# A change to a kernel

A Trainium2 kernel in Tile. Each change is traced through the code before it is run; then its result is given, and at the end why.

## The inputs

From the reference program:

~~~python
D_MODEL = 1024
BATCH = 1
SEQ = 1024
DEPTH = 1
CHUNK = 64
N_LEFT_CHUNKS = 8
HEAD_DIM = 64
N_HEADS_A = 8
N_HEADS_B = 8
WIDTH_A = N_HEADS_A * HEAD_DIM
WIDTH_B = N_HEADS_B * HEAD_DIM
MIX_WIDTH = WIDTH_A + WIDTH_B
MAX_REL = 128
Q_BLOCK = 128
D_FF = 2816
CONV_WIDTH = 3
EPS = 1e-6
NEG_INF = -1e30
kernel_name = "hybrid_chunked_stickbreaking_convffn"
_drawn_inputs = setup_inputs
def setup_inputs(seed: int = 0) -> dict:
    key = jax.random.key(seed)
    ks = jax.random.split(key, 16)
    f32 = jnp.float32
    x = jax.random.normal(ks[0], (BATCH, SEQ, D_MODEL), f32)
    norm1_g = 1.0 + 0.02 * jax.random.normal(ks[1], (DEPTH, D_MODEL), f32)
    w_in = jax.random.normal(ks[2], (DEPTH, D_MODEL, 3 * MIX_WIDTH), f32) * D_MODEL ** -0.5
    rel_bias = 0.1 * jax.random.normal(ks[3], (DEPTH, N_HEADS_A, 2 * MAX_REL + 1), f32)
    norm_a_g = 1.0 + 0.02 * jax.random.normal(ks[4], (DEPTH, WIDTH_A), f32)
    norm_b_g = 1.0 + 0.02 * jax.random.normal(ks[5], (DEPTH, WIDTH_B), f32)
    w_out = jax.random.normal(ks[6], (DEPTH, MIX_WIDTH, D_MODEL), f32) * MIX_WIDTH ** -0.5
    norm2_g = 1.0 + 0.02 * jax.random.normal(ks[7], (DEPTH, D_MODEL), f32)
    w_ffn_in = jax.random.normal(ks[8], (DEPTH, D_MODEL, 2 * D_FF), f32) * D_MODEL ** -0.5
    conv_w = jax.random.normal(ks[9], (DEPTH, CONV_WIDTH, 2 * D_FF), f32) * CONV_WIDTH ** -0.5
    conv_b = 0.01 * jax.random.normal(ks[10], (DEPTH, 2 * D_FF), f32)
    w_ffn_out = jax.random.normal(ks[11], (DEPTH, D_FF, D_MODEL), f32) * D_FF ** -0.5
    final_g = 1.0 + 0.02 * jax.random.normal(ks[12], (D_MODEL,), f32)
    return {"x": x, "norm1_g": norm1_g, "w_in": w_in, "rel_bias": rel_bias,
            "norm_a_g": norm_a_g, "norm_b_g": norm_b_g, "w_out": w_out,
            "norm2_g": norm2_g, "w_ffn_in": w_ffn_in, "conv_w": conv_w,
            "conv_b": conv_b, "w_ffn_out": w_ffn_out, "final_g": final_g}
def setup_inputs(seed=0):
    import zlib
    import numpy as np
    out = dict(_drawn_inputs(seed))
    spreads = {}
    factors = {'norm_a_g': 5.319, 'norm_b_g': 5.129, 'norm2_g': 5.023, 'conv_b': 8.0, 'final_g': 2.887}
    for name, (base, spread) in spreads.items():
        noise = np.random.default_rng([zlib.crc32(name.encode()), seed]).standard_normal(out[name].shape)
        drawn = base * np.exp(spread * noise) if base else spread * noise
        out[name] = __import__('jax').numpy.asarray(drawn.astype(out[name].dtype))
    for name, factor in factors.items():
        out[name] = (out[name] * factor).astype(out[name].dtype)
    return out
~~~

## The kernel

This version passes the check below. Parts that the changes do not touch are left out, as marked.

~~~python
from collections import deque
from contextlib import ExitStack, contextmanager
import concourse.bass as bass
import concourse.tile as tile
from concourse import mybir
from concourse._compat import with_exitstack
from concourse.masks import make_identity, make_lower_triangular
F32 = mybir.dt.float32
F32R = mybir.dt.float32r
BF16 = mybir.dt.bfloat16
AF = mybir.ActivationFunctionType
ALU = mybir.AluOpType
AX = mybir.AxisListType
P = 128
T = 1024
D = 1024
KT = 8
G = 2
GW = 512
# ... lines 20 to 25 left out
POOL_I = (0, 3, 6)
T_SLOTS = {
    "t2": ("s0", "s1", "s2", "s3"), "t3": ("s11", "s6", "h1", "l1"), "t4": ("h2", "l2", "x4", "x5"),
}
CHUNKS = (range(5), range(5, 10))
# ... lines 31 to 40 stand in the diff
EARLY = 2
ROW_STEP = 7
PATIENCE = 4
WARM = 10
TAIL_A = (6, 8, 4)
X2_TAGS = ("h1", "l1", "h2", "l2", "x4", "x5", "h0", "l0")
LATE_W = ("wo6", "wo7")
# ... lines 48 to 50 left out
def r32(ap):
    return ap.bitcast(F32)
@with_exitstack
def tile_hybrid_block(
    ctx: ExitStack,
    tc: tile.TileContext,
    xT: bass.AP,
    x_rows: bass.AP,
    consts: bass.AP,
# ... lines 60 to 65 stand in the diff
    outT: bass.AP,
):
    nc = tc.nc
    V, S, PE, GP = nc.vector, nc.scalar, nc.tensor, nc.gpsimd
    cp = ctx.enter_context(tc.tile_pool(name="cp", bufs=1))
    wp = ctx.enter_context(tc.tile_pool(name="wp", bufs=2))
    ps = ctx.enter_context(tc.tile_pool(name="ps", bufs=2, space=bass.MemoryType.PSUM))
    dp = ctx.enter_context(tc.tile_pool(name="dp", bufs=1, space=bass.MemoryType.DRAM))
    pools = {}
    @contextmanager
    def stage(name):
        with tc.tile_pool(
            name=f"{name}p", bufs=2, space=bass.MemoryType.PSUM, reuse_waits="tile"
        ) as pools["psum"]:
            with tc.tile_pool(name=f"{name}s", bufs=2, reuse_waits="tile") as pools["sbuf"]:
                yield
    def big(name):
        return pools["psum"].tile([P, 2 * GW], F32, tag="big", name=name)
# ... lines 84 to 87 left out
    def pj(name):
        return ps.tile([P, GW], F32, tag="pj", name=name)
# ... lines 90 to 102 left out
        (eng or V).tensor_tensor(out=out, in0=a, in1=r32(b), op=ALU.subtract)
    def split(hi, lo, src, eng=None):
        S.copy(hi, src)
        sub(lo, src, hi, eng)
    def weights(src, name, pool=wp, tags=("wh", "wl"), eng=None, raw=None, lo_eng=None, bufs=None):
        if raw is None:
            raw = wp.tile([P, D], F32, tag="wr", name=f"{name}_r", bufs=1)
        if src is not None:
            (eng or nc.sync).dma_start(raw, src)
        hi = pool.tile([P, D], F32R, tag=tags[0], name=f"{name}_h", bufs=bufs)
        lo = pool.tile([P, D], F32R, tag=tags[1], name=f"{name}_l", bufs=bufs)
        split(hi, lo, raw, lo_eng)
        return hi, lo
    def rows(g):
        return slice(g * GW, (g + 1) * GW)
    def mm3(outs, wh, wl, sl, mh, ml, first, last, groups=(0, 1)):
        for i, (w, t) in enumerate(((wh, mh), (wh, ml), (wl, mh))):
            for o, g in zip(outs, groups):
                PE.matmul(
                    o, w[:, sl], t[:, rows(g)],
                    start=first and i == 0, stop=last and i == 2,
                )
    def cols(k):
        return slice(k * P, (k + 1) * P)
    def root(r, sums, width):
        S.activation(r, sums, AF.Sqrt, bias=eps, scale=1.0 / width)
# ... lines 129 to 140 left out
    def across(ob, rn, c0, c1):
        for c in range(c0, c1):
            PE.transpose(ob[:, cols(c - c0)], rn[:, c : c + 1].to_broadcast([P, P]), ident)
    def spread(rn, c0, c1, rb, name):
        ob = med(f"{name}_rb")[:, : (c1 - c0) * P]
        across(ob, rn, c0, c1)
        S.copy(rb, ob)
    def hpair(k, name, tags=None):
        th, tl = tags or (f"h{k}", f"l{k}")
        return one(th, f"{name}h{k}", F32R), one(tl, f"{name}l{k}", F32R)
    rn1 = one("rn1", "rn1", shape=(P, 8))
    rn2 = one("rn2", "rn2", shape=(P, 8))
    rn3 = one("rn3", "rn3", shape=(P, 8))
    with tc.tile_pool(name="kp", bufs=2) as kp:
        def work(tag, name, dt=F32):
            return pools["sbuf"].tile([P, 2 * GW], dt, tag=tag, name=name)
        def half_work(tag, name, dt=F32, bufs=4):
            return pools["sbuf"].tile([P, GW], dt, tag=tag, name=name, bufs=bufs)
        def slot(k, name, dt=F32):
            return one(f"x{k}", name, dt, pool=cp if k < 8 else kp) if k < 8 else kp.tile(
                [P, T], dt, tag=f"x{k}", name=name, bufs=1
            )
        pe_order = tc.manual_schedule(engines={PE.engine})
# ... lines 164 to 166 left out
        zero = kp.tile([P, 2 * GW], BF16, tag="tmp", name="zero", bufs=3)
        V.memset(zero, 0.0)
        Y = [med("v_y0"), med("v_y1"), pj("v_y2"), pj("v_y3")]
        for n in range(WARM):
            PE.matmul(Y[n % 4], zero[:, :P], zero[:, :GW], start=True, stop=True)
        halves = (slice(0, GW), slice(GW, T))
        lo, hi = halves
        loads_order = tc.manual_schedule(engines={nc.sync.engine})
# ... lines 175 to 180 stand in the diff
        def plus(out, a, b, eng):
            eng.tensor_tensor(out=out, in0=a, in1=b, op=ALU.add)
        def scale_minus(out, a, scale, b):
            V.scalar_tensor_tensor(
                out=out, in0=a, scalar=scale, in1=b, op0=ALU.mult, op1=ALU.subtract
            )
        hh, hl, pre = [], [], []
        for k in range(KT):
# ... lines 189 to 195 stand in the diff
            def area(*tiles):
                return [t[:, r] for t in tiles for r in halves]
            def own(tag, dt=F32R, shape=(P, T)):
                return pools["sbuf"].tile(list(shape), dt, tag=tag, name=f"v_{tag}", bufs=1)
            w_areas = (
                (area(own("r0"), own("r1")), area(own("r2"), own("r3"))),
                tuple(
                    area(*(wp.tile([P, D], F32R, tag=t, name=f"v_{t}{i}") for i in range(2)))
                    for t in ("wh", "wl")
                ),
            )
            t_high = [
                area(*(kp.tile([P, T], F32R, tag="v", name=f"th{n}{i}", bufs=4) for i in range(2)))
                for n in range(2)
            ]
            t_low = area(own("l0"), own("l1"))
            t2_low = area(wp.tile([P, D], F32R, tag="wr", name="t2l", bufs=1)) + [
                kp.tile([P, GW], F32R, tag="eb", name=f"t2l{i}") for i in range(2)
            ]
            row = area(kp.tile([P, D], F32, tag="rb", name="row", bufs=1))
            ms = own("ms", F32, (P, 2 * KT))
            def bring(t, src, r):
# ... lines 218 to 241 left out
            def sums(p, k):
# ... lines 243 to 249 left out
                elif p == 3:
                    minus(w[:, lo], w[:, lo], u[:, lo], V)
                elif p == 4:
                    scale_minus(b[:, lo], b[:, lo], g1(4 + k), b[:, hi])
            def factors(p, k):
                a, b, u, w = xin[k], xin[4 + k], wv[k], wv[4 + k]
                high, low = w_areas[(1, 2, 5, 6, 7, 3, 4).index(p) % 2]
                src_w = {
                    1: u[:, lo], 2: w[:, lo], 5: u[:, hi], 6: u[:, lo], 7: u[:, hi], 3: w[:, lo],
                    4: w[:, hi],
                }[p]
                right = {
                    1: (hh[k][:, lo], hl[k][:, lo], None),
                    2: (hh[4 + k][:, lo], hl[4 + k][:, lo], None),
                    5: (t_high[0][k], t_low[k], a[:, hi]),
                    6: (t_high[1][k], t2_low[k], b[:, hi]),
                    7: (t_high[0][k], t_low[k], a[:, hi]),
                    3: (hh[4 + k][:, hi], hl[4 + k][:, hi], None),
                    4: (t_high[1][k], t_low[k], b[:, lo]),
                }[p]
                return right, (high[k], low[k], src_w)
# ... lines 271 to 288 stand in the diff
                    for j in range(4):
                        S.copy(Y[j], X[j])
                elif p == 2:
                    c11.extend(staged("c11"))
                    for j in range(4):
                        S.copy(c11[j], X[j])
                elif p == 6:
                    for j in range(4):
                        S.copy(u2[j], Y[j])
                elif p == 3:
                    for j in range(4):
                        plus(u2[j], u2[j], X[j], V)
            def give(ts, group, half, src=None):
                for j, t in enumerate(ts):
                    S.activation(
                        t, (src or ts)[j], AF.Copy, scale=rn1[:, 4 * half + j : 4 * half + j + 1]
                    )
                    o = (4 * half + j) * GW
                    nc.sync.dma_start(v_d[group][:P, o : o + GW], t)
                    if o and not group:
                        nc.sync.dma_start(v_d[0][P:, o - GW : o], t[:1, :])
            def extra(n):
                i = n - ROW_STEP
                if 0 <= i < 16:
                    S.activation(row[i % 2], row[i % 2], AF.Square, accum_out=ms[:, i : i + 1])
                    if i < 14:
                        bring_row(i + 2)
# ... lines 316 to 323 stand in the diff
                if steps[n] == (3, 3):
# ... lines 325 to 342 stand in the diff
            def s1(k):
                plus(wv[k][:, hi], wv[k][:, hi], wv[4 + k][:, hi], V)
            def begin(n):
                if n == -1:
                    for i in range(6):
                        parts(*steps[i])
                    for k in range(2):
                        enter(k, hi)
                        minus(xin[k][:, hi], xin[k][:, hi], xin[k][:, lo], V)
                if n == 3:
                    for k in range(2, 4):
                        enter(k, hi)
                        minus(xin[k][:, hi], xin[k][:, hi], xin[k][:, lo], V)
                    for k in range(2):
                        parts(2, 2 + k)
                        t1(2 * k)
                        t1(2 * k + 1)
                        s1(k)
                    for k in range(2):
                        parts(5, k)
                        s1(2 + k)
                if n == 7:
                    for k in range(2):
                        parts(5, 2 + k)
                    for k in range(4):
                        enter(4 + k, hi)
                        if k < 2:
                            sums(6, k)
                    parts(6, 0)
            begin(-1)
            for n, (p, k) in enumerate(steps):
                bank = X if p in (1, 2, 5, 3) else Y
                (th, tl, _), (wh, wl, _) = factors(p, k)
                for j in range(4):
                    for i, (t, w) in enumerate(((th, wh), (tl, wh), (th, wl))):
                        PE.matmul(
                            bank[j], t[:, cols(j)], w, start=p in (1, 5) and k == 0 and i == 0,
                            stop=k == 3 and i == 2, skip_group_check=True,
# ... lines 381 to 383 left out
                begin(n)
                if n >= 8:
                    if n + 6 < len(steps):
                        sums(*steps[n + 6])
# ... lines 388 to 395 stand in the diff
                self.due = 0.0
                self.after = [a for a in after if a]
                self.begun = self.done = False
        class Flow:
            def __init__(self):
                self.now, self.free, self.chains = 0.0, dict.fromkeys("VSGDL", 0.0), []
            def add(self, *ops, after=(), behind=None, slack=0.0):
                c = Chain(ops, self.now + LAG + slack, after, behind, slack)
                self.chains.append(c)
                return c
            def start(self, c):
                if c.behind and not c.behind.begun or not all(a.done for a in c.after):
                    return None
                ready = max([c.t] + [a.t for a in c.after])
                return max([ready] + [self.free[e] for e in c.ops[0][0]]), ready + c.due
            def step(self, limit=float("inf")):
                best = None
                for c in self.chains:
                    t = self.start(c)
                    if t is not None and t[0] <= limit and (best is None or t < best[0]):
# ... lines 416 to 424 left out
                c.t = t + busy + (wait if engines != "D" or not c.ops or c.ops[0][0] != "D" else 0)
# ... lines 426 to 430 left out
            def work(self, us):
                self.now += us
                while self.step(self.now):
                    pass
            def emit(self, *chains):
                for c in chains:
                    while not c.done:
                        if not self.step():
                            raise RuntimeError("a chain waits for what never comes")
# ... lines 440 to 445 left out
        flow = Flow()
        def on_v(n, do, own="V"):
            return own, n / 960 + 0.075, 0.09, do
# ... lines 449 to 452 left out
        def load(kb, do, us=2.2):
            return "D", kb / 260, us, do
        class Ring:
            def __init__(self, n):
                self.users, self.last = deque([None] * n), None
            def chain(self, *ops, after=(), then=(), slack=SLACK):
                head = flow.add(ops[0], after=[self.users[0], *after], behind=self.last)
                rest = flow.add(*ops[1:], after=[head, *then], slack=slack)
                head.due = rest.due = DUE
                self.users.popleft()
                self.users.append(rest)
                self.last = head
                return head, rest
        class Banks:
            def __init__(self, make, wait):
                self.make, self.wait, self.users = make, wait, deque([[], []])
            def free(self):
                return all(c.done and c.t <= flow.now for c in self.users[0])
            def get(self, name):
                self.wait(*self.users.popleft())
                mine = []
                self.users.append(mine)
                return self.make(name), mine
        fs = Ring(3)
        pjs = Banks(pj, flow.need)
# ... lines 478 to 484 stand in the diff
        def load_next(after):
            if w_list:
                src, name = w_list.pop()
                t = {}
                def begin():
                    t["r"] = wp.tile([P, D], F32, tag="wr", name=f"{name}_r", bufs=1)
                    nc.sync.dma_start(t["r"], src)
                w_next[:] = name, t, flow.add(load(512, begin), after=after)
        def fetch(queue=w_ready, pool=wp, tags=("wh", "wl"), bufs=None):
            if not w_next:
                return
            if (w_next[0] in LATE_W) != (queue is w_late):
                w_missed.append(1)
                return
            name, t, loaded = w_next
            w_next.clear()
            def high():
                t["h"] = pool.tile([P, D], F32R, tag=tags[0], name=f"{name}_h", bufs=bufs)
                S.copy(t["h"], t["r"])
            def low():
                t["l"] = pool.tile([P, D], F32R, tag=tags[1], name=f"{name}_l", bufs=bufs)
                sub(t["l"], t["r"], t["h"], V if name == LATE_W[1] else GP)
            rest = on_v(D, low, "VL") if name == LATE_W[1] else on_g(D, low)
            c = flow.add(on_s(D, high), rest, after=[loaded], slack=SLACK)
            c.due = DUE
            queue.append((t, c))
            load_next([c])
        load_next([])
        def take(queue=w_ready):
            t, c = queue.popleft()
# ... lines 515 to 521 stand in the diff
        A, B = slice(0, 64), slice(64, 128)
# ... lines 523 to 539 stand in the diff
                        on_v(GW, lambda: sub(qa[B, r], t["f"][A, :], qa[A, r]), "VL"),
# ... lines 541 to 546 stand in the diff
                    move(r, qb, qa, B, A),
                    low_rows(qb, B, B),
                    low_rows(qa, A, B),
                )
            for g in range(G):
                yield half(g)
        def stack_k(n, outs):
            s = 6 * (n % 2)
            ka, kb = slot(s + 2, f"ka{n}", F32R), slot(s + 3, f"kb{n}", F32R)
            la, lb = slot(s + 4, f"la{n}", F32R), slot(s + 5, f"lb{n}", F32R)
            qk_of[n] += [ka, kb, la, lb]
            def half(g):
                t, r = {}, rows(g)
                project = on_v(GW, lambda: scaled(outs[g], g, 1.0, f"k{n}", t))
                if n == 0:
                    parts = ((ka, la, A, A), (kb, lb, B, B), (ka, la, B, A), (kb, lb, A, B))
                    return fs.chain(project, *[
                        on_s(GW, lambda x=x, h=h, s=s: S.copy(x[h, r], t["f"][s, :]))
                        for x, _, h, s in parts
                    ], *[
                        on_v(GW, lambda x=x, y=y, h=h, s=s: sub(y[h, r], t["f"][s, :], x[h, r]), "VL")
                        for x, y, h, s in parts
                    ])
                head, rest = fs.chain(
                    project,
                    on_g(230, lambda: GP.tensor_copy(ka[:, r], t["f"])),
                    on_v(GW, lambda: sub(la[:, r], t["f"], ka[:, r]), "VL"),
                )
                rest = flow.add(
                    move(r, kb, ka, B, B), move(r, kb, ka, B, A), move(r, lb, la, B, B),
                    move(r, lb, la, B, A), move(r, ka, ka, A, B), move(r, la, la, A, B),
                    after=[rest],
                )
# ... lines 580 to 624 stand in the diff
            mine[g].append(first)
            qk_chains[n].append(rest)
        def load_v(n):
            src = v_d[n // 4].rearrange("p (t n c) -> p t n c", n=4, c=P)[:, :, n % 4, :]
            def whole(name):
                t = kp.tile([P, T], F32, tag="v", name=name, bufs=4)
                return t, t.rearrange("p (t c) -> p t c", c=P)
            if n >= 4:
                v_of[n], o = whole(f"v{n}")
                v_chains[n] = [flow.add(load(512, lambda: nc.sync.dma_start(o, src), 4.0))]
# ... lines 635 to 638 left out
            def bring():
                nc.sync.dma_start(o, src[:P])
                nc.sync.dma_start(nxt, src[1:])
            v_chains[n] = [flow.add(
                load(1024, bring, 5.0),
                on_v(T, lambda: V.tensor_tensor(out=d, in0=v, in1=d, op=ALU.subtract), "VL"),
            )]
        HS = (A, B)
        class BlockB:
# ... lines 648 to 651 left out
            def scores(self, h):
# ... lines 653 to 655 left out
                z, mine = bigs.get(f"z{self.nm}_{h}")
                w = nk * P
                at, parts = {
                    1: (P, ((0, 2 * P, -P),)), 5: (192, ((192, 320, 0), (GW, 320, 320))),
                }.get(nk, (0, ((0, GW, 0), (GW, w - GW, GW)) if nk > 4 else ((0, w, 0),)))
                for o, n, k0 in parts:
                    ks = slice(i * P + k0, i * P + k0 + n)
# ... lines 663 to 683 left out
            def turn(self, h, mate):
# ... lines 685 to 687 left out
                else:
                    self.at[h] = pools["sbuf"].tile(
                        [P, T + P], F32, tag="pt", name=f"t{self.nm}_{h}"
                    )
                for b0 in range(0, self.nk, 4):
                    tp, mine = meds.get(f"tp{self.nm}_{h}_{b0}")
# ... lines 694 to 726 left out
        class BlockA:
# ... lines 728 to 732 left out
            def scores(self, h):
# ... lines 734 to 737 left out
                s, mine = bigs.get(f"s{nm}")
# ... lines 739 to 755 left out
                st = kp.tile([P, 4], F32, tag="st", name=f"st{nm}", bufs=4)
# ... lines 757 to 787 left out
            def turn(self, h):
# ... lines 789 to 796 left out
                for name, c0, parts in turns:
                    tp, mine = meds.get(f"tp{nm}_{name}")
# ... lines 799 to 820 left out
        def flow_totals(sums, name, out, extra=()):
            o, mine = meds.get(f"{name}_ms")
# ... lines 823 to 841 left out
        def flow_spread(rn, g, rb, name):
            ob, mine = meds.get(f"{name}_rb")
# ... lines 844 to 847 left out
        def prepare_b(g):
            r = rows(g)
            for i in range(4, 8):
                if g == 0:
                    yh[i], yl[i] = hpair(i, "y")
                def begin(i=i):
                    for t, x in zip(spill[i - 4], (yh[i], yl[i])):
                        nc.sync.dma_start(r32(x[:, r]), t[:, r])
                yb_chains[i, g] = flow.add(load(512, begin), after=[spilled[i - 4]])
        def out_part(wh, wl, base, d, g, name):
            o, mine = pjs.get(f"{name}_{d}_{g}")
# ... lines 859 to 872 left out
            rb, rb_chains = rb_of[base]
            scaled = flow.add(
# ... lines 875 to 877 left out
            x2_chains[d, g] = flow.add(
                on_v(GW, lambda: V.tensor_tensor(out=x, in0=x, in1=o, op=ALU.add)),
                after=[scaled, x2_chains[d]],
            )
            mine.append(x2_chains[d, g])
            yield 0.68
        def load_x2(d):
            x2[d] = one(X2_TAGS[d], f"x2_{d}")
            x2_chains[d] = flow.add(load(512, lambda: nc.sync.dma_start(x2[d], xT[d])))
        def out_b(dps):
            for dp in dps:
                wh, wl = take()
                ds = (2 * dp, 2 * dp + 1)
                for d in ds:
                    if d not in x2:
                        load_x2(d)
                for g in range(G):
# ... lines 895 to 916 stand in the diff
        flow.drain()
        start.__exit__(None, None, None)
# ... lines 919 to 925 stand in the diff
            yield from out_b(range(EARLY, 4))
        fill = filler()
        done = [0.0]
        def run(amount):
            done[0] -= amount
            while done[0] < 0:
                c = next(fill, None)
                if c is None:
# ... lines 934 to 936 left out
        def ready(*chains):
            for c in chains:
                while not c.done or c.t > flow.now + 0.3:
                    us = next(fill, None)
                    if us is None:
                        break
# ... lines 943 to 954 left out
        spill = [
            [dp.tile([P, T], F32, tag=f"s{n}{i}", name=f"spill{n}_{i}") for i in range(2)]
# ... lines 957 to 960 left out
        def finish_b(n, y):
            gain, parts = c1(C_GY + 4 + n), []
            def half(r):
                t = {}
                def tile_(i):
                    t[i] = kp.tile([P, GW], F32R, tag="tmp", name=f"yb{n}_{i}_{r.start}", bufs=3)
                    return t[i]
                def low():
# ... lines 969 to 972 left out
                def keep(i):
                    return load(256, lambda: nc.sync.dma_start(spill[n][i][:, r], r32(t[i])))
# ... lines 975 to 984 left out
        with stage("b"):
# ... lines 986 to 995 left out
            for b in range(len(items) + 3):
# ... lines 997 to 1011 left out
                if ending:
# ... lines 1013 to 1016 left out
                    yy, mine = meds.get(f"y{pair[0].nm}")
# ... lines 1018 to 1020 left out
                    def copy(y=yb_of[n], yy=yy, i0=i0, i1=i1):
                        V.tensor_copy(
                            y.rearrange("p (c t) -> p c t", t=P)[:, i0 : i1 + 1 : i1 - i0, :],
                            yy[:, : 2 * P].rearrange("p (c t) -> p c t", t=P),
                        )
# ... lines 1026 to 1051 left out
        def collect(p, i, yy, mine):
            r, ops = rows(i // 4), []
            def copy():
                if i % 4 == 1:
                    yq_of[p] = kp.tile([P, GW], F32, tag="sq", name=f"yq{p}_{i}", bufs=1)
                V.tensor_copy(yq_of[p][:, (i % 4 - 1) * P : (i % 4 + 1) * P], yy[:, : 2 * P])
# ... lines 1058 to 1071 left out
            def low():
# ... lines 1073 to 1084 left out
        for b in range(len(blocks) + 2):
# ... lines 1086 to 1118 left out
            for h in range(2):
# ... lines 1120 to 1122 left out
                if ending and h == 0 and ending.i % 2:
# ... lines 1124 to 1127 left out
                    yy, mine = meds.get(f"yy{ending.p}_{ending.i}")
# ... lines 1129 to 1136 left out
        for _ in range(TAIL_A[0]):
            next(fill, None)
        while w_next[0] not in LATE_W:
            next(fill)
        fetch(w_late, kp, ("x8", "x9"), 1)
        for _ in w_missed:
# ... lines 1143 to 1147 left out
        rba = kp.tile([P, T], F32, tag="rb", name="rba", bufs=1)
        for _ in range(TAIL_A[1]):
# ... lines 1150 to 1157 left out
        for _ in fill:
            pass
        while w_next[0] not in LATE_W:
# ... lines 1161 to 1164 left out
        def x2_part(x2, d, r, accs, pool, name, sq=None):
            own = KT - len(accs)
# ... lines 1167 to 1202 left out
            up_w[ct] = [wp.tile([P, D], F32R, tag=t, name=f"up{ct}_{t}") for t in ("wh", "wl")]
# ... lines 1204 to 1208 left out
                at1 = wp.tile([P, 2 * GW], F32, tag="wr", name="n2_at1", bufs=1)
# ... lines 1210 to 1233 left out
    with stage("ffn"):
        fp = pools["sbuf"]
        def at(slot, name, dt=F32):
            pool = wp if slot == "wr" else fp if slot[0] == "s" else cp
            return pool.tile([P, T], dt, tag=slot, name=name, bufs=1)
        def minus(out, a, b, eng):
            eng.tensor_tensor(out=out, in0=a, in1=b, op=ALU.subtract)
        def plus(out, a, b, eng):
            eng.tensor_tensor(out=out, in0=a, in1=b, op=ALU.add)
        def piece(src, name, eng=None):
# ... lines 1244 to 1264 left out
                self.w = [wp.tile([P, D], F32R, tag=t, name=f"up{self.f}{t}") for t in ("wh", "wl")]
# ... lines 1266 to 1322 left out
        def product(o, f, left, what, start=True):
# ... lines 1324 to 1552 left out
        def high(src, name):
# ... lines 1554 to 1557 left out
            else:
                if (n - RING) % 2 == 0:
                    halves_of[0] = [
                        wp.tile([P, D], F32R, tag=t, name=f"{name}{t}") for t in ("wh", "wl")
# ... lines 1562 to 1598 left out
        dn_p, x2n, u2n, bank = {}, [None] * KT, [], {}
# ... lines 1600 to 1618 left out
        ready = iter([(i, p) for _, i, p in entries])
        steps = {}
# ... lines 1621 to 1633 left out
        waiting = []
        def freed(i, p):
            if p < 5:
                free = {5: (1, 0), 6: (3, 2)}.get(i, ())
# ... lines 1638 to 1655 left out
        def last_down(chunk, x2):
# ... lines 1657 to 1663 left out
            def final(c0, c_end):
                sl = slice(c0 * P, c_end * P)
                last = accs[: {3: 1, 6: 2, 8: 4}[c_end]]
# ... lines 1667 to 1671 left out
                rb = fp.tile([P, GW], F32, tag="eb", name=f"n3_{c0}_rbs", bufs=1)[:, :n]
# ... lines 1673 to 1692 left out
            for c0, c_end in LAST:
                sl = slice(c0 * P, c_end * P)
                for d in range(KT):
# ... lines 1696 to 1704 left out
                    last = accs[: {3: 1, 6: 2, 8: 4}[c_end]]
# ... lines 1706 to 1750 left out
        for d, slot in enumerate(("h4", "l4", "h5", "l5", "h6", "l6", "h7", "l7")):
# ... lines 1752 to 1754 left out
        for n, (c, i, p) in enumerate(entries):
            ps_ = CHUNKS[c]
            if p == ps_[0]:
# ... lines 1758 to 1763 left out
                if (c, i) == (0, 2):
                    waiting += [(q, k) for q in range(5, 10) for k in (0, 1)]
                    for pair in early:
                        for slot in pair:
                            load_down(*waiting.pop(0), slot)
# ... lines 1769 to 1798 left out
def _layout(inputs):
    import numpy as np
    def a(name):
        return np.asarray(inputs[name])
    def cols(v):
        return v.reshape(-1, P).T
    def tiles(w):
        k, n = w.shape
# ... lines 1807 to 1812 stand in the diff
    idx = np.clip(np.arange(2 * P)[None, :] - np.arange(P)[:, None], -P, P) + P
    conv_w = a("conv_w")[0]
    consts = np.concatenate(
        [
            cols(a("norm1_g")[0]), cols(a("norm2_g")[0]), cols(a("norm_a_g")[0]),
            cols(a("norm_b_g")[0]), cols(a("final_g")), cols(conv_w[0]), cols(conv_w[1]),
            cols(conv_w[2]), cols(a("conv_b")[0]), np.broadcast_to(rel[:, -1], (P, 8)),
            np.zeros((P, GW), np.float32),
        ],
        axis=1,
    )
    return {
        "xT": a("x")[0, ::-1].T.reshape(KT, P, T),
        "x_rows": a("x")[0, ::-1].reshape(KT, P, D),
        "consts": consts,
# ... lines 1828 to 1833 stand in the diff
    }
def kernel(**inputs):
    import numpy as _np
    import concourse.bacc as _bacc
    from concourse.bass_utils import run_bass_kernel_spmd as _run
    nc = _bacc.Bacc("TRN2", target_bir_lowering=False, num_devices=1)
    arrays, args = {}, []
    for name, v in _layout(inputs).items():
        v = _np.ascontiguousarray(v)
        arrays[f"in_{name}_dram"] = v
        args.append(
            nc.dram_tensor(f"in_{name}_dram", v.shape, mybir.dt.from_np(v.dtype), kind="ExternalInput").ap()
        )
    out = nc.dram_tensor("out_0_dram", (KT, P, T), F32, kind="ExternalOutput").ap()
# ... lines 1848 to 1850 left out
    return _np.ascontiguousarray(r.results[0]["out_0_dram"].reshape(D, T)[:, ::-1].T)[None]
~~~

## The check

Each version is built for the chip and then run in the instruction-level simulator with its race detector on. The run must end, and the outputs must be finite and agree with the reference within bounds. A version can fail by a data race, a semaphore race, a deadlock, NaN or inf, wrong values, a read of memory that it has not written, or a refusal by the build. The simulator fills memory that was never written with NaN and refuses most reads of bytes that still belong to an earlier tile. Tile gives a tile its slot at its first write; tiles of one tag take their slots in the order in which the code first writes them, while other ready work may be reordered; a deadlock over slots is found when the kernel is built.

## Change 1, to the kernel above

~~~diff
--- before.py
+++ after.py
@@ -31,10 +31,10 @@
 LAST = ((0, 3), (3, 6), (6, 8))
 ORDER_B = (7, 0, 6, 1, 5, 2, 4, 3)
 POOL_D = {3: (2,), 6: (6, 7), 8: (2, 4)}
-RATE_B, LEAD_B = 19.0, 8.0
-RATES_A, LEAD_A = (18.0, 22.0, 23.0, 20.0), 6.5
+RATE_B, LEAD_B = 10.5, 8.0
+RATES_A, LEAD_A = (11.0, 12.0, 13.0, 12.0), 6.5
 LAG = 0.25
-START = 8.0
+START = 2.0
 SLACK = 0.6
 DUE = 1.0
 DRAIN = 1.6
@@ -60,6 +60,7 @@
     toep: bass.AP,
     w_in: bass.AP,
     w_v: bass.AP,
+    w_q: bass.AP,
     w_out: bass.AP,
     w_up: bass.AP,
     w_dn: bass.AP,
@@ -175,6 +176,8 @@
         loads_order.__enter__()
         own_order = tc.manual_schedule(engines={V.engine, S.engine, GP.engine})
         own_order.__enter__()
+        t_d = {p: dp.tile([P, 4 * T], F32, tag=f"t{p}", name=f"t_d{p}") for p in (5, 6, 7, 4)}
+        q_d = [dp.tile([P, T], F32, tag=f"q{n}", name=f"q_d{n}") for n in range(8)]
         v_d = [dp.tile([P + 1 - i, 4 * T], F32, tag=f"v{i}", name=f"v_d{i}") for i in range(2)]
         def minus(out, a, b, eng):
             eng.tensor_tensor(out=out, in0=a, in1=b, op=ALU.subtract)
@@ -189,7 +192,7 @@
             a, b = hpair(k, "hT")
             hh.append(a)
             hl.append(b)
-        def all_v():
+        def all_vq():
             xin = [slot(k, f"xin{k}") for k in range(KT)]
             wv = [slot(8 + k, f"wv{k}") for k in range(4)]
             wv += [kp.tile([P, T], F32, tag=f"y{k}", name=f"wv{4 + k}", bufs=1) for k in range(4)]
@@ -271,18 +274,46 @@
             def parts(p, k):
                 if p in (1, 2):
                     enter(k + 4 * (p == 2), lo)
-                for h, l, src in factors(p, k)[::-1]:
-                    if src is not None:
-                        split(h, l, src)
+                right, left = factors(p, k)
+                split(*left)
+                if right[2] is not None:
+                    split(*right)
+                    for i in range(2):
+                        o = (2 * k + i) * GW
+                        nc.sync.dma_start(t_d[p][:, o : o + GW], r32(right[i]))
             first, second = (big(f"v_x{i}") for i in range(2))
             X = area(first, second)
             steps = [(p, k) for p in (1, 2, 5, 6, 7, 3, 4) for k in range(4)]
+            def q_area(p, k):
+                high, low = w_areas[(2, 5, 6, 7, 3, 4, 1).index(p) % 2 if p != 1 else 1]
+                return high[k], low[k]
+            def q_sums(p, k):
+                u, w = wq[k], wq[4 + k]
+                if p == 5:
+                    plus(u[:, hi], u[:, hi], w[:, hi], V)
+                elif p == 6:
+                    minus(u[:, lo], u[:, hi], u[:, lo], V)
+                elif p == 7:
+                    minus(u[:, hi], u[:, lo], w[:, hi], V)
+                elif p == 3:
+                    minus(w[:, lo], w[:, lo], u[:, lo], V)
+            def q_parts(p, k):
+                u, w = wq[k], wq[4 + k]
+                split(*q_area(p, k), {
+                    1: u[:, lo], 2: w[:, lo], 5: u[:, hi], 6: u[:, lo], 7: u[:, hi], 3: w[:, lo],
+                    4: w[:, hi],
+                }[p])
+            def bring_t(p):
+                for k in range(4):
+                    for i, t in enumerate(factors(p, k)[0][:2]):
+                        o = (2 * k + i) * GW
+                        nc.sync.dma_start(r32(t), t_d[p][:, o : o + GW])
             def staged(name):
                 return [
                     kp.tile([P, GW], F32, tag="tmp", name=f"{name}{j}", bufs=3) if j < 3 else own("c", F32, (P, GW))
                     for j in range(4)
                 ]
-            raw0 = []
+            wq = []
             c11, u2, m5 = [], [t[:, lo] for t in xin[:4]], [t[:, hi] for t in xin[:4]]
             def behind(p):
                 if p == 1:
@@ -316,8 +347,6 @@
                 if steps[n] == (7, 2):
                     for j in range(4):
                         S.copy(m5[j], X[j])
-                    raw0.append(wp.tile([P, D], F32, tag="wr", name="raw0_0", bufs=1))
-                    nc.sync.dma_start(raw0[0], w_in[12])
                 if steps[n] == (3, 0):
                     for j in range(4):
                         plus(m5[j], m5[j], Y[j], V)
@@ -325,18 +354,19 @@
                     both = ms.rearrange("p (t h) -> p t h", h=2)
                     plus(rn1, both[:, :, 0], both[:, :, 1], V)
                     root(rn1, rn1, D)
-                    raw0.append(kp.tile([P, D], F32, tag="rb", name="raw0_1", bufs=1))
-                    nc.sync.dma_start(raw0[1], w_in[16])
                     give(c11, 0, 0)
-                if steps[n] == (4, 0):
-                    pre.append(weights(None, "qk00", raw=raw0[0]))
                 if steps[n] == (4, 1):
                     give(m5, 1, 1)
                     give(u2, 0, 1)
-                if steps[n] == (4, 2):
-                    pre.append(weights(None, "qk01", raw=raw0[1]))
                 if steps[n] == (4, 3):
                     give(staged("c21"), 1, 0, Y)
+                for t in range(KT):
+                    if n == 18 + t - t // 4:
+                        wq.append(
+                            slot(8 + t, f"wq{t}") if t < 4 else
+                            kp.tile([P, T], F32, tag=f"y{t - 4}", name=f"wq{t}", bufs=1)
+                        )
+                        nc.sync.dma_start(wq[t], w_q[t])
             def t1(k):
                 a = xin[k]
                 S.activation(a[:, hi], a[:, hi], AF.Copy, scale=g1(k))
@@ -388,8 +418,74 @@
                     for i in range(13 if n == 8 else n + 4, min(n + 4 + 1, len(steps))):
                         parts(*steps[i])
                 extra(n)
+                if n + 4 >= len(steps):
+                    q_parts(*steps[n + 4 - len(steps)])
+            u2, m5 = ([t[:, r] for t in (slot(4 + j, f"uq{j}_{i}") for j in range(4))] for i, r in enumerate(halves))
+            c11 = staged("cq11")
+            out = []
+            def keep(ts, group, half):
+                for j, t in enumerate(ts):
+                    nc.sync.dma_start(q_d[4 * group + j][:, rows(half)], t)
+            for n, (p, k) in enumerate(steps):
+                bank = X if p in (1, 2, 5, 3) else Y
+                (th, tl, _), (wh, wl) = factors(p, k)[0], q_area(p, k)
+                for j in range(4):
+                    for i, (w, t) in enumerate(((wh, th), (wh, tl), (wl, th))):
+                        PE.matmul(
+                            bank[j], w[:, cols(j)], t, start=p in (1, 5) and k == 0 and i == 0,
+                            stop=k == 3 and i == 2, skip_group_check=True,
+                        )
+                if k == 3:
+                    if p == 1:
+                        for j in range(4):
+                            S.copy(Y[j], X[j])
+                    elif p == 2:
+                        for j in range(4):
+                            S.copy(c11[j], X[j])
+                        keep(c11, 0, 0)
+                    elif p == 6:
+                        for j in range(4):
+                            S.copy(u2[j], Y[j])
+                    elif p == 3:
+                        for j in range(4):
+                            plus(u2[j], u2[j], X[j], V)
+                        keep(u2, 0, 1)
+                if n + 6 < len(steps):
+                    q_sums(*steps[n + 6])
+                if n + 4 < len(steps):
+                    q_parts(*steps[n + 4])
+                if n == 0:
+                    bring_t(5)
+                    bring_t(6)
+                if (p, k) == (6, 0):
+                    bring_t(7)
+                if (p, k) == (3, 0):
+                    bring_t(4)
+                    for j in range(4):
+                        plus(m5[j], m5[j], Y[j], V)
+                    keep(m5, 1, 1)
+                if (p, k) == (7, 2):
+                    for j in range(4):
+                        S.copy(m5[j], X[j])
+                    raw = wp.tile([P, D], F32, tag="wr", name="raw0", bufs=1)
+                    nc.sync.dma_start(raw, w_in[16])
+                if (p, k) == (4, 0):
+                    h, l = own("r0"), own("r1")
+                    split(h, l, raw)
+                    pre.append((h, l))
+                if (p, k) == (4, 1):
+                    out.append(kp.tile([P, T], F32, tag="rb", name="rb1", bufs=1))
+                    for c in range(2):
+                        across(X[c], rn1, 4 * c, 4 * c + 4)
+                        S.copy(out[0][:, rows(c)], X[c])
+                if (p, k) == (4, 3):
+                    c21 = staged("cq21")
+                    for j in range(4):
+                        S.copy(c21[j], Y[j])
+                    keep(c21, 1, 0)
+            return out[0]
         S.preload_act_table_set("sqrt_and_others")
-        all_v()
+        rb1 = all_vq()
         class Chain:
             def __init__(self, ops, t, after, behind, slack):
                 self.ops, self.t, self.behind, self.slack = list(ops), t, behind, slack
@@ -478,7 +574,7 @@
         w_list = []
         for n in range(1, 8):
             ct = 12 + n if n < 4 else n - 4
-            w_list += [(w_in[ct], f"q{n}"), (w_in[ct + 4], f"k{n}")]
+            w_list.append((w_in[ct + 4], f"k{n}"))
         w_list += [(w_out[d], f"wo{d}") for d in (0, 1, 2, 3, 6, 4, 5, 7)]
         w_list.reverse()
         w_ready, w_late, w_next, w_missed = deque(), deque(), [], []
@@ -515,7 +611,8 @@
             flow.need(c)
             return t["h"], t["l"]
         def scaled(o, g, scale, name, t):
-            t["f"] = kp.tile([P, GW], F32, tag="tmp", name=f"{name}_f{g}", bufs=3)
+            if "f" not in t:
+                t["f"] = kp.tile([P, GW], F32, tag="tmp", name=f"{name}_f{g}", bufs=3)
             V.scalar_tensor_tensor(
                 out=t["f"], in0=o, scalar=scale, in1=rb1[:, rows(g)], op0=ALU.mult, op1=ALU.mult
             )
@@ -523,17 +620,22 @@
         qk_of, v_of, qk_chains, v_chains = {}, {}, {}, {}
         def move(t, x, y, a, b):
             return load(128, lambda: nc.sync.dma_start(r32(x[b, t]), r32(y[a, t])))
-        def stack_q(n, outs):
+        def stack_q(n):
             s = 6 * (n % 2)
             qa, qb = slot(s, f"qa{n}", F32R), slot(s + 1, f"qb{n}", F32R)
             qk_of[n] = [qa, qb]
             def half(g):
                 t, r = {}, rows(g)
-                project = on_v(GW, lambda: scaled(outs[g], g, 0.125, f"q{n}", t))
+                def begin():
+                    t["f"] = kp.tile([P, GW], F32, tag="tmp", name=f"q{n}_f{g}", bufs=3)
+                    nc.sync.dma_start(t["f"], q_d[n][:, r])
+                bring = load(256, begin)
+                project = on_v(GW, lambda: scaled(t["f"], g, 0.125, f"q{n}", t), "VL")
                 def low_rows(x, a, b):
                     return load(128, lambda: nc.sync.dma_start(r32(x[b, r]), t["f"][a, :]))
                 if n == 0:
                     return fs.chain(
+                        bring,
                         project,
                         on_s(GW, lambda: S.copy(qa[A, r], t["f"][A, :])),
                         on_s(GW, lambda: S.copy(qb[B, r], t["f"][B, :])),
@@ -541,6 +643,7 @@
                         on_v(GW, lambda: sub(qb[A, r], t["f"][B, :], qb[B, r]), "VL"),
                     )
                 return fs.chain(
+                    bring,
                     project,
                     on_s(GW, lambda: S.copy(qa[:, r], t["f"])),
                     on_v(GW, lambda: sub(t["f"].bitcast(F32R), t["f"], qa[:, r]), "VL"),
@@ -580,45 +683,48 @@
                 return head, rest
             for g in range(G):
                 yield half(g)
-        def project_qk(n):
+        def project_k(n):
             qk_chains[n] = []
-            for what, stack in (("q", stack_q), ("k", stack_k)):
-                wh, wl = take()
-                outs, mine = [None] * G, [None] * G
-                st = stack(n, outs)
-                steps = [(g, k) for g in range(G) for k in range(KT)]
-                if n == 7 and what == "k":
-                    steps = [(g, k) for ks in ((4, 5, 6, 7), (1,), (0, 2, 3)) for g in range(G) for k in ks]
-                count, ready = [0] * G, 0
-                for i, (g, k) in enumerate(steps):
-                    if n == 7 and what == "k" and i in (8, 10):
-                        if i == 10:
-                            load_x2(0)
-                            load_x2(1)
-                        prepare_b(i // 10)
-                    if not count[g]:
-                        for _ in range(PATIENCE):
-                            if pjs.free():
-                                break
-                            yield None
-                        outs[g], mine[g] = pjs.get(f"{what}{n}_p{g}")
-                    count[g] += 1
-                    last = count[g] == KT
-                    mm3(outs[g : g + 1], wh, wl, cols(k), hh[k], hl[k], count[g] == 1, last, (g,))
-                    flow.work(0.68)
-                    if i == len(steps) - 1:
-                        fetch()
-                    ready += last
-                    while ready and at["qk"] >= n - 2:
-                        stacked(n, st, mine, ready, count)
-                        ready -= 1
-                    yield 0.68
-                while ready:
-                    if at["qk"] >= n - 2:
-                        stacked(n, st, mine, ready, count)
-                        ready -= 1
-                    else:
+            wh, wl = take()
+            outs, mine = [None] * G, [None] * G
+            st, queries = stack_k(n, outs), stack_q(n)
+            steps = [(g, k) for g in range(G) for k in range(KT)]
+            if n == 7:
+                steps = [(g, k) for ks in ((4, 5, 6, 7), (1,), (0, 2, 3)) for g in range(G) for k in ks]
+            count, ready = [0] * G, 0
+            for i, (g, k) in enumerate(steps):
+                if at["qk"] >= n - 2:
+                    qk_chains[n] += [rest for _, rest in queries]
+                if n == 7 and i in (8, 10):
+                    if i == 10:
+                        load_x2(0)
+                        load_x2(1)
+                    prepare_b(i // 10)
+                if not count[g]:
+                    for _ in range(PATIENCE):
+                        if pjs.free():
+                            break
                         yield None
+                    outs[g], mine[g] = pjs.get(f"k{n}_p{g}")
+                count[g] += 1
+                last = count[g] == KT
+                mm3(outs[g : g + 1], wh, wl, cols(k), hh[k], hl[k], count[g] == 1, last, (g,))
+                flow.work(0.68)
+                if i == len(steps) - 1:
+                    fetch()
+                ready += last
+                while ready and at["qk"] >= n - 2:
+                    qk_chains[n] += [rest for _, rest in queries]
+                    stacked(n, st, mine, ready, count)
+                    ready -= 1
+                yield 0.68
+            while ready:
+                if at["qk"] >= n - 2:
+                    qk_chains[n] += [rest for _, rest in queries]
+                    stacked(n, st, mine, ready, count)
+                    ready -= 1
+                else:
+                    yield None
         def stacked(n, st, mine, ready, count):
             g = sum(c == KT for c in count) - ready
             first, rest = next(st)
@@ -895,22 +1001,16 @@
                     for d in ds:
                         yield from out_part(wh, wl, 4, d, g, "pb")
                 fetch()
-        rb1 = kp.tile([P, T], F32, tag="rb", name="rb1", bufs=1)
         flow.free.update(V=START, S=START)
-        qk_chains[0] = []
-        for what, stack in (("q", stack_q), ("k", stack_k)):
-            outs = [(big if what == "q" else pj)(f"{what}0_p{g}")[:, :GW] for g in range(G)]
-            st = stack(0, outs)
-            w = pre["qk".index(what)]
-            for g in range(G):
-                for k in range(KT):
-                    mm3(outs[g : g + 1], *w, cols(k), hh[k], hl[k], k == 0, k == KT - 1, (g,))
-                    flow.work(0.68)
-                    if what == "q" and g == 0 and k in (5, 7):
-                        c = k // 2 - 2
-                        spread(rn1, 4 * c, 4 * c + 4, rb1[:, rows(c)], f"n1_{c}")
-                qk_chains[0].append(next(st)[1])
-            fetch()
+        outs = [pj(f"k0_p{g}") for g in range(G)]
+        qk_chains[0] = [rest for _, rest in stack_q(0)]
+        st = stack_k(0, outs)
+        for g in range(G):
+            for k in range(KT):
+                mm3(outs[g : g + 1], *pre[0], cols(k), hh[k], hl[k], k == 0, k == KT - 1, (g,))
+                flow.work(0.68)
+            qk_chains[0].append(next(st)[1])
+        fetch()
         S.preload_act_table_set("sigmoid_and_others")
         for n in range(2):
             load_v(n)
@@ -919,7 +1019,7 @@
         at = {"qk": -1, "av": -1}
         def filler():
             for n in range(1, 8):
-                yield from project_qk(n)
+                yield from project_k(n)
             yield from out_b(range(EARLY))
             while at["qk"] < 6:
                 yield None
@@ -1807,6 +1907,7 @@
         return w.reshape(k // P, P, n // P, P).transpose(2, 1, 0, 3).reshape(n // P, P, k)
     w_in = a("w_in")[0]
     w_v = np.concatenate([w_in[:, 2560:3072], w_in[:, 1024:1536]], axis=1)
+    w_q = np.concatenate([w_in[:, 1536:2048], w_in[:, :512]], axis=1)
     w_out = a("w_out")[0].reshape(2, 4, P, 4, 2 * P)[::-1].transpose(0, 3, 2, 1, 4).reshape(8, P, D)
     w_v = w_v.reshape(8, P, D)
     rel = a("rel_bias")[0]
@@ -1828,6 +1929,7 @@
         "toep": rel[:, idx].transpose(1, 0, 2),
         "w_in": tiles(w_in),
         "w_v": w_v,
+        "w_q": w_q.reshape(8, P, D),
         "w_out": w_out,
         "w_up": tiles(a("w_ffn_in")[0]),
         "w_dn": a("w_ffn_out")[0].reshape(NF, P, D),
~~~

### Trace

1. Diff in order:
 - Pacing constants RATE_B, RATES_A and START change.
 - A DRAM input `w_q` is added.
 - DRAM tiles are added: `t_d` for products 5, 6, 7 and 4 ([128, 4096]), and `q_d` (eight [128, 1024]).
 - `all_v` becomes `all_vq`. `parts` also stores the token-side sums to `t_d`. `q_area`, `q_sums`, `q_parts` and `bring_t` are new.
 - The raw0 loads and `pre.append` lines leave the V loop. `wq[t]` loads enter it, on tags x8..x11 and y0..y3.
 - A second 28-step loop computes queries in X and Y. It uses tiles on x4..x7 (`uq`), tmp and c (`cq11`, `cq21`), wr (`raw0`), r0/r1 and rb (`rb1`).
 - `w_list` loses the q entries; `scaled` reuses `t["f"]`; `stack_q` loads from `q_d`; `project_k` replaces `project_qk`; the head start now runs k only.
 - The host layout adds `w_q`.

2. Layout. `w_q` concatenates columns 1536:2048 and then :512. The old code took `ct = 12 + n if n < 4 else n - 4`, so columns 1536 + 128n for n = 0..3 and 128(n−4) for the others. `q_d[4 * group + j]` gives group 0 to n = 0..3. These agree.

3. Algebra of the query side. Let A be the transposed weight: A11 = u lo, A12 = w lo, A21 = u hi, A22 = w hi. At p = 5, u hi becomes A21 + A22 = S1. At p = 6, u lo becomes S1 − A11 = S2. At p = 7, u hi becomes S2 − A22, which is −S3. At p = 3, w lo becomes A12 − S2 = S4, as in the printed line of `sums`. The token-side sign for 7 is in a left-out line. The collection steps c11, u2, m5 and Y mirror `behind` and `extra`. `w[:, cols(j)]` as stationary against `t` [128, 512] gives a [128, 512] fp32 output, which is one bank.

4. Do the wq loads displace live wv tiles? Condition `n == 18 + t - t // 4`: t = 0..3 at n = 18..21, and t = 4..7 at n = 21..24. The last printed read of wv[k], k < 4, is in `sums(3, k)`, step 20 + k, issued at n = 14 + k, so by n = 17. The last read of wv[4+k] is `parts(4, k)`, step 24 + k, at n = 20 + k, so 20..23, each one trip before its load. Later calls of `factors` only form slices of those tiles. No displacement.

5. Staging areas. q p=1 takes area 1. Its splits are at V n = 24..27, after V p=3 (area 1) ends at n = 23. q p=2 takes area 0 with splits at q n = 0..3, after V p=4 (area 0). `own("r0")` at (4, 0), n = 24, follows the last area-0 use, p = 3 at n = 23. Closed.

6. Token sums brought back. `bring_t(5)` and `bring_t(6)` are at q n = 0, with V's products 7 and 4 already issued. `bring_t(7)` at (6, 0), n = 12, overwrites t_high[0] and t_low after p = 5 (n = 8..11). `bring_t(4)` at (3, 0), n = 20, writes t_high[1] and t_low after p = 6 and p = 7. Does `raw` on tag wr at n = 18 strand t2l? Product 4 uses `t_low`, not `t2_low`, so t2l's last read is p = 6 at n = 15. Closed. All t_d columns (2k + i)·512 are written in `parts` for the products whose `right[2]` is not None: 5, 6, 7, 4.

7. The new accumulators: `u2, m5 = ([t[:, r] for t in (slot(4 + j, f"uq{j}_{i}") for j in range(4))] for i, r in enumerate(halves))`. How many tiles is that? The inner `slot` call runs once per i and j. For i = 0 it makes uq0_0..uq3_0, and u2 takes their lo halves. For i = 1 it makes uq0_1..uq3_1, and m5 takes their hi halves. So eight tiles share four tags x4..x7, each [128, 1024] fp32. In V the corresponding line takes both halves of the same four `xin` tiles, so there it is four tiles on four slots.

8. Capacity of those tags. `slot` for k < 8 goes through `one(..., pool=cp)`, and `cp` is opened with `bufs=1`. The body of `one` is left out, but the same call makes a new tile under a new name for every n in `qa{n}` on the same tags, so a tag acts as one rotating slot. The lo and hi byte ranges do not matter: a slot belongs to one tile at a time, and a tile is released after all its accessors.

9. First writes and last uses, by trip:
 - n = 15, (6, 3): `S.copy(u2[j], Y[j])` is the first write of uq{j}_0, which takes slot x{4+j} once xin is gone.
 - n = 18, (7, 2): `S.copy(m5[j], X[j])` is the first write of uq{j}_1, which needs the same slot.
 - n = 23, (3, 3): `plus(u2[j], u2[j], X[j], V)` and then `keep(u2, 0, 1)` are the last accessors of uq{j}_0.
 So uq{j}_1's slot comes free only after the n = 23 add and its store.

10. Could the scheduler delay the m5 copy past n = 23? Two things refuse it. First, `own_order` is a manual schedule over V, S and GP, and no exit from it is printed before the loop. The S copies of `q_parts(3, k)` with k = 2, 3 (steps 22 and 23, issued at n = 18 and 19) come in code order beside or after the m5 copy, and p = 3's matmuls need those splits. Secondly, even with free ordering, the m5 copy reads X as left by p = 5, while the p = 3 matmuls at n = 20..23 accumulate into X: `bank = X if p in (1, 2, 5, 3)`. The dependency tracker orders those writes after the read.

11. The cycle: m5 copy (n = 18) waits for release of uq{j}_0. That release waits for the add at n = 23. The add reads X[j] after the p = 3 matmuls, n = 20..23. Those matmuls wait for the m5 copy to have read X[j]. It holds for all four j and does not depend on timing.

12. Remaining places, briefly. `q_d` gets (0, 0), (0, 1), (1, 1) and (1, 0), so all halves are written before `stack_q` reads them. `rb1` takes tag rb after `row` is done. In `project_k` the generator `queries` is exhausted after its first drain, so the later `+=` lines add nothing. `pre[0]` is the k pair from `w_in[16]`, which is n = 0's key tile. No second fault shows.

13. Weighing: the data side looks consistent, but the pair uq{j}_0 and uq{j}_1 have overlapping lifetimes on a one-deep tag and form a closed wait on every schedule. A slot cycle is found when the kernel is built, before any value is computed. The expected first failure is a deadlock. The remaining doubt is the hidden body of `one`.

Verdict before the run: it deadlocks (chance of passing: 6 in 100).

### Result

The version deadlocked.

~~~text
DeadlockException: Deadlock detected!
Tile uq0_1_870 (needed by I-1200, InstTensorCopy from kernel.py::469) is waiting for a slot of tag 'x4' of pool 'cp' (bufs=1); all of that tag's slots are held by uq0_0_866.
If the tiles on a line above must be live at the same time, raise bufs= for their tag or give some of them another tag.
  line 1950, in kernel: with tile.TileContext(nc, schedule_with_timeline_sim=True) as tc:
~~~

## Trying a fix

Steps 7 to 11 found this: the message's uq0_1_870 waits for tag x4 (cp, bufs=1), held by uq0_0_866. I-1200 is a tensor copy, likely the first m5 copy. The repair creates each uq tile once and gives its two halves to u2 and m5.

~~~diff
--- before.py
+++ after.py
@@ -421,5 +421,6 @@
                 if n + 4 >= len(steps):
                     q_parts(*steps[n + 4 - len(steps)])
-            u2, m5 = ([t[:, r] for t in (slot(4 + j, f"uq{j}_{i}") for j in range(4))] for i, r in enumerate(halves))
+            uq = [slot(4 + j, f"uq{j}") for j in range(4)]
+            u2, m5 = ([t[:, r] for t in uq] for r in halves)
             c11 = staged("cq11")
             out = []
~~~

Four tiles now share x4 to x7 one to one, so the m5 copy needs no second slot and may run while u2 is live. The halves cover disjoint columns and the space stays the same. Both stores finish before the later tiles of tags x4 to x7 take the slots. The main risk is a fault the deadlock hid: the q_d loads, the tmp ring or the paced schedule. The algebra and the staging areas recount cleanly, so passing is more likely. Chance of passing: 77 in 100.

The patched version passed the check.

The run confirms that one set of four uq tiles removes the slot deadlock and that no second fault stood behind it in this check; the patched version was not run on a chip. The patch cures the fault for the check. It gives up no part of the change, since `u2` and `m5` keep disjoint halves. The printed lines show no other place to mend. The message places I-1200 at `kernel.py::469`. Counted from the hunk header of change 1, that line is `S.copy(m5[j], X[j])`, and the name `uq0_1` gives j = 0, so I-1200 is the first m5 copy.

## Why change 1 failed

The deciding rule is that a one-slot tag serves one tile until that tile's last accessor, whichever columns the tile uses. It comes from the stated slot rules and from the message.

Before the change no uq tiles existed. The token-by-value loop kept both accumulators in halves of the same `xin[:4]` tiles, which had their slots already, so its m5 copy needed no new one.

On a chip. The build stops while the instructions are being ordered, so no program exists and nothing reaches a chip.

The trace in hindsight. The verdict before the run was right, by the real cause. Step 7 decided it by counting the tiles against the tags; steps 9 and 11 closed the cycle.

One small slip: step 6 puts the last read of `t2l` at n = 15. The tile on tag wr holds only the first two entries of `t2_low`, so its last read is at k = 1, n = 13; the entries for k = 2, 3 are on tag eb. The load of `raw` at n = 18 is later either way.

Step 10 is loose where it says that the product 3 splits for k = 2, 3 come "beside or after the m5 copy". The k = 2 split, step 22, is issued at trip 18 before the `(p, k) == (7, 2)` block, so only k = 3 comes after. The X dependency alone carries the cycle.

Step 8 rested in part on the left-out body of `one`; the message settles it. Step 10's manual schedule rested partly on unprinted lines and was not needed. Step 12's finding of no second fault agrees with the patched version, which passed.

To carry over. When a comprehension hands out halves of a work tile on a one-slot tag, count how many times the allocating call runs. If more tiles come out than the tag has slots, check whether an earlier one's last accessor must come, directly or through other instructions, after the first write of the one that waits for its slot.
